# A change to a kernel

A Trainium2 kernel in raw Bass. Each change is traced through the code before it is run; then its result is given, and at the end why.

## The inputs

From the reference program:

~~~python
D_MODEL = 1024
BATCH = 1
SEQ = 2048
DEPTH = 1
DEC_BATCH = 8
DEC_SEQ = 1
PAST_LEN = 1024
PAGE_SIZE = 128
A_HEADS = 4
A_HEAD_DIM = 64
IDX_HEADS = 8
IDX_DIM = 32
TOPK_MAX = 256
Q_BLOCK = 128
DN_HEADS = 4
DN_HEAD_DIM = 64
DN_CONV = 4
SSM_HEADS = 8
SSM_HEAD_DIM = 64
SSM_GROUPS = 2
SSM_STATE = 128
SSM_CONV = 4
CHUNK = 64
MEM_LEN = 256
X_HEADS = 4
X_HEAD_DIM = 64
D_FF = 11 * D_MODEL // 4
FFN_CONV = 3
EPS = 1e-6
A_W = A_HEADS * A_HEAD_DIM
DN_W = DN_HEADS * DN_HEAD_DIM
SSM_W = SSM_HEADS * SSM_HEAD_DIM
SSM_CONV_CH = SSM_W + 2 * SSM_GROUPS * SSM_STATE
MIX_W = A_W + DN_W + SSM_W
X_W = X_HEADS * X_HEAD_DIM
IN_SIZES = (A_W, A_W, A_W, IDX_HEADS * IDX_DIM, IDX_DIM, IDX_HEADS,
            3 * DN_W, DN_HEADS, DN_HEADS, DN_W,
            SSM_W, SSM_CONV_CH, SSM_HEADS)
N_IN = 3 * A_W + IDX_HEADS * IDX_DIM + IDX_DIM + IDX_HEADS + 4 * DN_W + 2 * DN_HEADS + SSM_W + SSM_CONV_CH + SSM_HEADS
kernel_name = 'hybrid_dsa_deltanet_ssd_step'
~~~

The reference program's inputs, by name, type and shape:

~~~text
x_prompt: float32 [1, 2048, 1024]
x_sample: float32 [8, 1, 1024]
cache_k: float32 [1, 80, 128, 4, 64]
cache_v: float32 [1, 80, 128, 4, 64]
cache_idx_k: float32 [1, 80, 128, 32]
state_dn_conv: float32 [1, 8, 3, 768]
state_dn: float32 [1, 8, 4, 64, 64]
state_ssm_conv: float32 [1, 8, 3, 1024]
state_ssm: float32 [1, 8, 8, 64, 128]
state_ffn_conv: float32 [1, 8, 2, 2816]
cache_mem_k: float32 [1, 8, 256, 4, 64]
cache_mem_v: float32 [1, 8, 256, 4, 64]
page_table: int32 [8, 8]
mem_prompt: float32 [1, 256, 1024]
g_pre_mix: float32 [1, 1024]
w_in: float32 [1, 1024, 3640]
dn_conv_w: float32 [1, 4, 768]
dn_a_log: float32 [1, 4]
dn_dt_bias: float32 [1, 4]
dn_norm_g: float32 [1, 64]
ssm_conv_w: float32 [1, 4, 1024]
ssm_conv_b: float32 [1, 1024]
ssm_a_log: float32 [1, 8]
ssm_dt_bias: float32 [1, 8]
ssm_d: float32 [1, 8]
ssm_norm_g: float32 [1, 512]
w_out: float32 [1, 1024, 1024]
g_post_mix: float32 [1, 1024]
g_pre_x: float32 [1, 1024]
w_xq: float32 [1, 1024, 256]
w_xk: float32 [1, 1024, 256]
w_xv: float32 [1, 1024, 256]
w_xo: float32 [1, 256, 1024]
g_post_x: float32 [1, 1024]
g_pre_ffn: float32 [1, 1024]
w_gate: float32 [1, 1024, 2816]
w_up: float32 [1, 1024, 2816]
ffn_conv_w: float32 [1, 3, 2816]
w_down: float32 [1, 2816, 1024]
g_post_ffn: float32 [1, 1024]
~~~

## The kernel

This version passes the check below. Parts that the changes do not touch are left out, as marked.

~~~python
from contextlib import ExitStack
import numpy as np
import concourse.bass as bass
from concourse import mybir
F32 = mybir.dt.float32
F32R = mybir.dt.float32r
BF16 = mybir.dt.bfloat16
I32 = mybir.dt.int32
U32 = mybir.dt.uint32
ALU = mybir.AluOpType
ACT = mybir.ActivationFunctionType
AX = mybir.AxisListType
# ... lines 13 to 15 left out
KT = D // P
# ... lines 17 to 30 left out
FF = 2816
FT = FF // P
# ... lines 33 to 50 left out
def wait(eng, sem, value):
    if not (isinstance(value, int) and value <= 0):
        eng.wait_ge(sem, value)
def turns(eng, lo, hi, body):
# ... lines 55 to 57 left out
    if (hi - lo) // 2 > 1:
        with eng.Fori(lo // 2, hi // 2) as k:
# ... lines 60 to 64 left out
class Link:
    def __init__(self, eng, sem, base=0):
        self.eng, self.sem, self.base, self.n = eng, sem, base, 0
    def __call__(self, ins):
        self.n += 1
        ins.then_inc(self.sem, 1)
        self.eng.wait_ge(self.sem, self.base + self.n)
class Scope(ExitStack):
# ... lines 73 to 75 left out
    def sb(self, name, shape, dt=F32, side="left"):
        return self.enter_context(self.nc.sbuf_tensor(f"{self.name}_{name}", shape, dt, side=side))
    def sb_twin(self, name, shape):
        with self.nc.sbuf_tensor(f"{self.name}_{name}", shape, F32) as whole:
# ... lines 80 to 101 left out
def split_weights(pool, N, i):
# ... lines 103 to 106 left out
    pool.tensor_tensor(N["w_lo"][:, i.u], a, hi.bitcast(F32), ALU.subtract).then_inc(N["c_split"], 1)
def stage_norm_project(nc, A, N, hn_all):
    with Scope(nc, "np") as s:
# ... lines 110 to 130 left out
        c_hi, c_lo, c_whi, c_wlo = s.sem("hi"), s.sem("lo"), s.sem("whi"), s.sem("wlo")
# ... lines 132 to 134 left out
        with nc.Block() as block:
            @block.sync
            def _(sp):
                sp.dma_start(ident[:], A["ident"]).then_inc(c_const, 16)
                sp.dma_start(gain[:], A["g_pre_mix"]).then_inc(c_const, 16)
                def load(i):
                    wait(sp, c_norm, i.t - 1)
                    sp.dma_start(x[:, i.u], A["x"][i.t]).then_inc(c_x[i.u], 16)
                def store(i):
                    sp.wait_ge(c_out, 4 * i.t + 4)
                    sp.dma_start(A["tm"][i.t], out[:, i.u]).then_inc(c_store[i.u], 16)
                    sp.dma_start(A["v_out"][i.t], out[:, i.u, 0:256]).then_inc(c_store[i.u], 16)
                def body(i):
                    load(i)
                    store(i.back(2))
                turns(sp, 0, 2, load)
                for k in range(KT):
                    sp.dma_start(w[:, k], A["w_tm"][:, k, 0:TM_S]).then_inc(c_w[k], 16)
                sp.dma_start(w_s[:], A["w_tm"][:, :, TM_S:TM_W]).then_inc(c_ws, 16)
                turns(sp, 2, 4, body)
                turns(sp, 4, NT, body)
                for u in range(2):
                    sp.dma_start(N["w"][:, u], A["w_fm"][u]).then_inc(N["c_w"][u], 16)
                turns(sp, NT - 2, NT, store)
            @block.gpsimd
            def _(pool):
                pool.memset(N["one"][:], 1.0).then_inc(N["c_one"], 1)
                pool.wait_ge(N["c_one"], 1)
                for u in range(2):
                    split_weights(pool, N, Turn(0, u))
            @block.scalar
            def _(act):
# ... lines 167 to 174 left out
                def split(i):
                    act.wait_ge(c_hT, i.t * 2 + 2)
                    wait(act, c_mm, (i.t - 1) * 3)
                    act.activation(hi[:, i.u], hT[:, i.u], ACT.Copy).then_inc(c_hi, 1)
# ... lines 179 to 203 left out
            def _(dve):
# ... lines 205 to 212 left out
                def gained(i):
                    wait(dve, c_kept, i.t - 1)
                    wait(dve, c_lo, i.t - 1)
# ... lines 216 to 221 left out
                def split(i):
                    dve.wait_ge(c_hi, i.t + 1)
                    dve.tensor_tensor(lo[:, i.u], hT[:, i.u], hi[:, i.u].bitcast(F32), ALU.subtract).then_inc(c_lo, 1)
# ... lines 225 to 232 left out
                for k in range(KT):
                    dve.wait_ge(c_whi, k + 1)
                    dve.tensor_tensor(w_lo[:, k], w[:, k], w_hi[:, k].bitcast(F32), ALU.subtract).then_inc(c_wlo, 1)
# ... lines 236 to 239 left out
            def _(pe):
# ... lines 241 to 246 left out
                def project(i, first=False):
                    pe.wait_ge(c_lo, i.t + 1)
# ... lines 249 to 274 left out
def stage_feature_projection(nc, A, N, hn_all, hn_lo):
    with Scope(nc, "fp") as s:
# ... lines 277 to 285 left out
        c_hi, c_lo, c_split = s.sem("hi"), s.sem("lo"), N["c_split"]
# ... lines 287 to 291 left out
        with nc.Block() as block:
            @block.sync
            def _(sp):
# ... lines 295 to 328 left out
            def _(act):
# ... lines 330 to 353 left out
                for at, n in chunks:
                    act.activation(hn_hi[:, :, at:at + n], hn_all[:, :, at:at + n],
                                   ACT.Copy).then_inc(c_hi, 1)
# ... lines 357 to 366 left out
            def _(dve):
                dve.memset(raw[:, :, 0:3], 0.0).then_inc(c_zero, 1)
                for c, (at, n) in enumerate(chunks):
                    dve.wait_ge(c_hi, c + 1)
                    dve.tensor_tensor(hn_lo[:, :, at:at + n], hn_all[:, :, at:at + n],
                                      hn_hi[:, :, at:at + n].bitcast(F32), ALU.subtract).then_inc(c_lo, 1)
                def body(i):
                    link = Link(dve, c_dve, 3 * i.t)
                    dve.wait_ge(c_raw, 5 * i.t + 5)
                    wait(dve, c_store[i.u], 16 * i.k)
                    new = raw[:, i.u, 3 + SEQ:3 + NTOK]
                    dve.tensor_scalar(acc[:, i.u, 0:SEQ], raw[:, i.u, 3:3 + SEQ], taps(i.t, 3), None, ALU.mult)
                    link(dve.tensor_scalar(acc[:, i.u, SEQ:], new, taps(i.t, 3), None, ALU.mult))
                    for j in (2, 1, 0):
                        old = extra[:, i.t, 8 + NB * j:8 + NB * (j + 1)]
                        a, b = acc[:, i.u, 0:SEQ], acc[:, i.u, SEQ:]
                        dve.scalar_tensor_tensor(a, raw[:, i.u, j:j + SEQ], taps(i.t, j), a, ALU.mult, ALU.add)
                        ins = dve.scalar_tensor_tensor(b, old, taps(i.t, j), b, ALU.mult, ALU.add)
                        link(ins) if j else ins.then_inc(c_conv, 1)
                dve.wait_ge(c_extra, 16)
                turns(dve, 0, 2, body)
                turns(dve, 2, NC, body)
                for t in range(NA):
                    for c, (at, n) in enumerate(chunks):
                        dve.wait_ge(c_top, 5 * t + c + 1)
                        dve.tensor_tensor(half[:, 1, at:at + n], raw[:, (NC + t) % 2, 3 + at:3 + at + n],
                                          half[:, 0, at:at + n].bitcast(F32), ALU.subtract).then_inc(c_sub, 1)
            @block.tensor
            def _(pe):
                def body(i, first=False):
                    pe.wait_ge(c_split, 2 * i.t + 2)
                    for c, (at, n) in enumerate(chunks):
                        if first:
                            pe.wait_ge(c_lo, c + 1)
                        else:
                            pe.wait_ge(c_raw, 5 * (i.t - 1) + c + 1)
                        split_matmul(pe, ps[:, c, 0:n], [
                            (w_hi[:, i.u, bass.ts(k, P)], w_lo[:, i.u, bass.ts(k, P)],
                             hn_hi[:, k, at:at + n], hn_lo[:, k, at:at + n]) for k in range(KT)]).then_inc(c_mm, 1)
                body(Turn(0, 0), first=True)
                turns(pe, 1, FM, body)
            @block.gpsimd
            def _(pool):
                steps = sorted(Halves.SUM_STEPS) + [FM]
                for lo, hi in zip(steps, steps[1:]):
                    Halves.sum_step(pool, A, N["c_sum"], lo)
                    turns(pool, lo, hi, lambda i: split_weights(pool, N, i))
G_IW, G_BETA, G_DT, G_G, G_A = 0, 8, 12, 20, 24
class Steps:
# ... lines 416 to 423 left out
    def wait(self, eng, t, name):
        wait(eng, self.sem, self.at(t, name))
# ... lines 426 to 431 left out
class Recurrences:
# ... lines 433 to 484 left out
    def work(self, pool, step):
# ... lines 486 to 500 left out
        elif step == 3:
            pool.wait_ge(self.c_d, 2)
            link(pool.tensor_tensor(self.vn[:], self.v[:], self.vn[:], ALU.subtract))
# ... lines 504 to 538 left out
def stage_scan(nc, A, gates, masks, sel):
    with Scope(nc, "sn") as s:
# ... lines 541 to 571 left out
        H = s.sb("H", [SN, SH, SP])
# ... lines 573 to 585 left out
        py = Steps(s.sem("pe_ssd_out"), "flipy")
# ... lines 587 to 609 left out
        with nc.Block() as block:
            @block.sync
            def _(sp):
# ... lines 613 to 657 left out
            def _(pool):
# ... lines 659 to 662 left out
                def first_T(t):
# ... lines 664 to 667 left out
                    gi.done(pool.tensor_tensor(T[:], heads(m(M_ID), 4), T[:], ALU.subtract), "T")
                def first_TT(t):
# ... lines 670 to 673 left out
                    gi.done(pool.tensor_tensor(TT[:, t % 2], heads(m(M_ID), 4), TT[:, t % 2], ALU.subtract), "TT")
# ... lines 675 to 743 left out
            def _(act):
# ... lines 745 to 831 left out
            def _(dve):
# ... lines 833 to 841 left out
                def update_T(t, l):
                    pl.wait(dve, t, f"y{l}")
                    vl.done(dve.tensor_tensor(T[:], T[:], four(b_a), ALU.subtract), f"T{l}")
                def update_TT(t, l):
                    pl.wait(dve, t, f"yt{l}")
                    vl.done(dve.tensor_tensor(TT[:, t % 2], TT[:, t % 2], four(b_b), ALU.subtract), f"TT{l}")
# ... lines 848 to 858 left out
                def decays(t):
# ... lines 860 to 863 left out
                    vh.done(dve.tensor_tensor(dec[:], four(b_d), bcast(gcs[:, 0:4], P), ALU.subtract), "dec")
                    vh.done(dve.tensor_tensor(gcs[:, 24:36], gcs[:, 12:24], gcs[:, 0:12], ALU.subtract), "diff")
# ... lines 866 to 887 left out
                def right_side(t):
                    pt.wait(dve, t, "ks")
                    gb.wait(dve, t, "bv")
                    for h in range(4):
                        ins = dve.scalar_tensor_tensor(rhs[:, h], (b_c, b_d)[h % 2][:, bass.ts(h // 2, DD)], eb[:, h:h + 1],
                                                       bv[:, h], ALU.mult, ALU.subtract)
# ... lines 894 to 929 left out
                def ssd_decay(t):
# ... lines 931 to 933 left out
                    for g, bank in enumerate((b_1, b_2)):
                        vq.done(dve.tensor_tensor(df[:, g * HP:(g + 1) * HP], four(bank),
                                                  bcast(gcs[:, 4 + g * HP:4 + (g + 1) * HP], P), ALU.subtract), f"df{g}")
# ... lines 937 to 1081 left out
            def _(pe):
# ... lines 1083 to 1309 left out
def stage_index(nc, A, gates, masks, score):
    with Scope(nc, "ix") as s:
# ... lines 1312 to 1349 left out
        with nc.Block() as block:
            @block.sync
            def _(sp):
# ... lines 1353 to 1405 left out
            def _(pe):
# ... lines 1407 to 1448 left out
            def _(act):
                act.dma_start(fm[:, 0:NC], A["conv"][:, :, SEQ:NTOK].rearrange("c p b -> p c b")).then_inc(c_fm, 16)
                act.dma_start(fm[:, NC:], A["a_fm"][0:4, :, SEQ:NTOK].rearrange("c p b -> p c b")).then_inc(c_fm, 16)
                act.preload_act_table_set(LOG_EXP)
                act.wait_ge(c_in, 32)
                act.activation(eb[:], raw[:, :, 8:12], ACT.Exp, scale=-1.0)
                act.activation(na[:], par[:, 12:24], ACT.Exp).then_inc(c_a, 1)
                act.wait_ge(c_v, 2)
                act.activation(e[:], e[:], ACT.Exp, scale=-1.0).then_inc(c_a, 1)
                act.wait_ge(c_v, 4)
                act.activation(l[:], w_[:], ACT.Ln).then_inc(c_a, 1)
                for i, (c0, size) in enumerate(flips):
                    act.wait_ge(c_flip, i + 1)
                    act.activation(tm[:, c0:c0 + size].rearrange("b c p -> b (c p)"), ps[i][0:NB, 0:size * P],
                                   ACT.Copy).then_inc(c_tm, 1)
                for at, (n, h) in enumerate(items):
                    if at - 4 in sample_at:
                        j = sample_at[at - 4]
                        b, (to, size) = j // 3, schunks[j % 3]
                        act.wait_ge(c_smm, j + 1)
                        act.activation(rs[rows_of(b), b // 2, to:to + size], ps[RING + j % 2][rows_of(b), 0:size],
                                       ACT.Relu).then_inc(c_srel, 1)
                    w = units[n][2]
                    act.wait_ge(c_mm, at + 1)
                    wait(act, c_acc, at - RING + 1)
                    act.activation(rel[:, at % RING, 0:w], ps[at % RING][:, 0:w], ACT.Relu).then_inc(c_rel, 1)
            @block.vector
            def _(dve):
# ... lines 1477 to 1488 left out
                link(dve.tensor_scalar(w_[:], w_[:], 1.0, 1e-30, ALU.subtract, ALU.max))
# ... lines 1490 to 1531 left out
class Selection:
# ... lines 1533 to 1541 left out
    def buffers(self, s):
        self.junk = s.sb("junk", [P, 2, SEQ], BF16)
        self.low = s.sb("low", [P, P * (SEL[HERE - 1] + 1)], BF16)
# ... lines 1545 to 1568 left out
    def count_here(self, dve, n):
# ... lines 1570 to 1572 left out
        dve.tensor_scalar(self.low[:, 0:src.shape[1]], src, self.fb[:, n:n + 1].bitcast(F32), None, ALU.is_ge, ALU.add,
# ... lines 1574 to 1595 left out
def threshold_ops(dve, link, sel, junk, lo, carry, ties, thr, room, c_near, c_tie):
# ... lines 1597 to 1625 left out
    link(dve.scalar_tensor_tensor(room[:], cnt[:], 2.0, ties[:], ALU.mult, ALU.subtract))
    link(dve.tensor_tensor(room[:], room[:], sel.target[:, 1], ALU.subtract))
# ... lines 1628 to 1632 left out
def mask_ops(dve, link, s, dst, eq, cum, thr, room, steps=range(5)):
    for step in steps:
# ... lines 1635 to 1642 left out
        else:
            link(dve.tensor_scalar(dst, dst, 1.0, MASKED, ALU.subtract, ALU.mult))
def stage_attend(nc, A, R, masks, sel, score, thr, room):
    with Scope(nc, "at") as s:
# ... lines 1647 to 1678 left out
        parts = [[(k0, min(CHUNK, P * (b + 1) - k0)) for k0 in range(0, P * (b + 1), CHUNK)] for b, _ in units]
# ... lines 1680 to 1684 left out
        with nc.Block() as block:
            @block.sync
            def _(sp):
# ... lines 1688 to 1719 left out
            def _(pe):
# ... lines 1721 to 1778 left out
            def _(act):
                act.preload_act_table_set(LOG_EXP)
                def exp(n):
                    b, h = units[n]
                    w = P * (b + 1)
                    act.wait_ge(c_max, n + 1)
                    wait(act, c_o, b - 1)
                    act.activation(L[:, n % 3, 0:w], L[:, n % 3, 0:w], ACT.Exp, scale=AD ** -0.5,
                                   bias=nm[:, n % 3:n % 3 + 1], accum_out=rs[:, b % 2, h:h + 1]).then_inc(c_exp, 1)
                act.wait_ge(c_near, 1)
                for n in range(NSEL):
                    src = block_of(score, n)
                    p, w = src.shape
                    wait(act, c_tie, n - 1)
                    act.activation(junk_2[0:p, n % 2, 0:w], src, ACT.Sign, bias=sel.nfb[0:p, n:n + 1].bitcast(F32),
                                   accum_out=ties[0:p, n:n + 1]).then_inc(c_tie, 1)
                for n, to in enumerate(("mkT", "mv")):
                    act.wait_ge(c_mk, n + 1)
                    act.activation(R[to][:], p_of[n][:], ACT.Copy).then_inc(c_mcp, 1)
                exp(0)
                for n in range(len(units)):
                    if n + 1 < len(units):
                        exp(n + 1)
                    for c, (k0, w) in enumerate(parts[n]):
                        j = first[n] + c
                        act.wait_ge(c_tp, j + 1)
                        wait(act, c_pv, j - 2)
                        act.activation(pT[:, j % 3, 0:w // P], p_t[j % 3][:, 0:w // P], ACT.Copy).then_inc(c_pT, 1)
            @block.vector
            def _(dve):
# ... lines 1809 to 1861 left out
def stage_mix(nc, A, R, hn_all):
    with Scope(nc, "mc") as s:
# ... lines 1864 to 1892 left out
        AT, N = PT - 2, PT + 1
# ... lines 1894 to 1945 left out
        with nc.Block() as block:
            @block.sync
            def _(sp):
# ... lines 1949 to 2036 left out
            def _(act):
# ... lines 2038 to 2123 left out
            def _(pool):
                pool.memset(K[:, NPG], 0.0)
                pool.memset(V[:, NPG, 0:AH * AD], 0.0)
                pool.memset(V[:, :, AH * AD:], 1.0).then_inc(c_zero, 1)
                pool.memset(Q, 0.0)
                pool.memset(oTs[:, :, NB:], 0.0).then_inc(c_zero, 1)
                for step in range(15):
                    rec.work(pool, step)
            @block.vector
            def _(dve):
# ... lines 2134 to 2249 left out
                def page_shift(b):
                    dve.wait_ge(c_over, b + 1)
                    dve.tensor_tensor(lt[:, b % 2], lt[:, b % 2], heads(p_b, T), ALU.subtract).then_inc(c_high, 1)
# ... lines 2253 to 2350 left out
            def _(pe):
# ... lines 2352 to 2539 left out
class Halves:
    SPANS = [(0, 344), (688, 344), (1376, 340)]
    A11, A12, A21, A22 = range(4)
    S2, S1, S3, S4 = range(4)
    ORDER = 7
# ... lines 2545 to 2552 left out
                 18: [(S4, "w_quarter", A12, True)]}
    @staticmethod
    def tokens(p, half):
        at, n = Halves.SPANS[p]
        return slice(at + half * n, at + half * n + n)
    @staticmethod
    def sum_step(pool, A, c_sum, t):
        if t not in Halves.SUM_STEPS:
            return
        before = sum(len(v) for k, v in Halves.SUM_STEPS.items() if k < t)
        wait(pool, c_sum, 16 * before)
        rows = lambda ap: ap.rearrange("f p n -> (f p n)").rearrange("(r c) -> r c", c=2048)
        for to, of, n, add in Halves.SUM_STEPS[t]:
            dst, src = rows(A["w_sum"][to]), rows(A[of][n])
            if add:
                pool.dma_start(dst, src, accum_op=ALU.add, max_dma_last_dim=8192).then_inc(c_sum, 16)
            else:
                pool.dma_start(dst, src).then_inc(c_sum, 16)
def stage_ffn_up(nc, A, hn, F, c_sum):
    with Scope(nc, "fu") as s:
        H, HK, O = Halves.SPANS[0][1], KT // 2, Halves.ORDER
        G = HK * P
        LAST = len(Halves.SPANS) - 1
        FIRST = Halves.GROUPS[0][1]
        UNITS = len(Halves.SPANS) * FT
        val, v_lo = s.sb_twin("v", [P, O, HK, H])
        v_hi = s.sb("v_hi", [P, O, HK, H], F32R)
        w0, w1, w2 = s.sb("w0", [P, 2, 3, G]), s.sb("w1", [P, 2, G]), s.sb("w2", [P, 2, G])
        w_hi, w_lo = s.sb("w_hi", [P, O, G], F32R), s.sb("w_lo", [P, O, G], F32R)
        extra = s.sb("extra", [P, FT, FFN_EXTRA])
        tail = s.sb("tail", [P, FT, 2 + NB])
        raw = s.sb("raw", [P, 2, 2 + 2 * H])
        up = s.sb("up", [P, 2 * H])
        u3 = s.sb("u3", [P, H])
        acc = s.sb("acc", [P, NPAD - Halves.SPANS[LAST][0]])
        ps = [s.ps(f"m{o}", [P, CHUNK]) for o in range(O)]
        c_w_one = s.sems("w_one", FIRST)
        c_w0, c_w1, c_w2 = s.sems("w0", 2), s.sem("w1"), s.sem("w2")
        c_extra, c_store, c_tail, c_zero = s.sem("extra"), s.sem("store"), s.sem("tail"), s.sem("zero")
        c_hi, c_lo = s.sems("hi", 3), s.sems("lo", 3)
        c_vsum, c_vhi, c_vlo = s.sems("vsum", O), s.sems("vhi", O), s.sems("vlo", O)
        c_prod, c_ea, c_ed = s.sem("prod"), s.sem("out_act"), s.sem("out_dve")
        c_conv, c_act, c_mul, c_dve, c_keep = s.sem("conv"), s.sem("act"), s.sem("mul"), s.sem("dve"), s.sem("keep")
        taps = lambda f, j: extra[:, f, j:j + 1]
        unit = lambda i: (i // FT, i % FT, i % 2)
        span = lambda i: Halves.SPANS[i // FT]
        opens = lambda i: i % FT == 0
        closes = lambda i: (i + 1) % FT == 0 and i + 1 < UNITS
        done_0 = lambda i: i + FIRST
        PLAIN = {0: (0, 0), 1: (1, 0), 6: (1, 1)}
        SLOT = {3: (0, 0), 2: (0, 1), 5: (1, 0), 4: (1, 1)}
        def quarter(p, k, half):
            return hn[:, k * HK:(k + 1) * HK, Halves.tokens(p, half)]
        def moving(p, o):
            n = Halves.SPANS[p][1]
            if o in PLAIN:
                return quarter(p, *PLAIN[o])
# ... lines 2610 to 2631 stand in the diff
        def high_of(g):
            at, n = Halves.GROUPS[g]
            return w_hi[:, at:at + n]
        def low_of(g):
            at, n = Halves.GROUPS[g]
            return w_lo[:, at:at + n]
        with nc.Block() as block:
            @block.sync
            def _(sp):
                def load(i, g, sem):
                    at, n = Halves.GROUPS[g]
                    for o in range(at, at + n):
                        name, which = Halves.SOURCE[o]
                        sp.dma_start(factors(i, g)[:, o - at], A[name][which, i % FT]).then_inc(sem or c_w_one[o], 16)
                def load_0(i):
                    if i < UNITS:
                        if i >= 2:
                            sp.wait_ge(c_lo[0], done_0(i - 2))
                        load(i, 0, c_w0[i % 2])
                def load_1(i):
                    if i < UNITS:
                        wait(sp, c_lo[1], i)
                        load(i, 1, c_w1)
                def load_2(i):
                    if i < UNITS:
                        wait(sp, c_lo[2], i)
                        load(i, 2, c_w2)
                def store(i):
                    p, f, u = unit(i)
                    at, n = span(i)
                    wide = NPAD - at if p == LAST else 2 * n
                    sp.wait_ge(c_mul, i + 1)
                    sp.dma_start(A["act"][f, :, at:at + wide], acc[:, 0:wide]).then_inc(c_store, 16)
                sp.wait_ge(c_sum, 16 * sum(len(v) for v in Halves.SUM_STEPS.values()))
                load(0, 0, None)
                load_1(0)
                load_2(0)
                load_0(1)
                sp.dma_start(extra[:], A["ffn_extra"]).then_inc(c_extra, 16)
                for i in range(UNITS):
                    load_1(i + 1)
                    load_0(i + 2)
                    if i == UNITS - FT + 2:
                        for o in range(O):
                            sp.wait_ge(c_vlo[o], len(Halves.SPANS))
                    if i >= UNITS - FT + 2:
                        F.begin(sp, A, i - (UNITS - FT + 2))
                    if i:
                        store(i - 1)
                    load_2(i + 1)
                store(UNITS - 1)
                sp.wait_ge(c_keep, UNITS)
                sp.dma_start(A["ffn_tail"].rearrange("f p n -> p f n"), tail[:]).then_inc(c_tail, 16)
                sp.wait_ge(c_store, 16 * UNITS)
                sp.wait_ge(c_tail, 16)
            @block.tensor
            def _(pe):
                def product(i, o):
                    n = span(i)[1]
                    split_matmul(pe, ps[o][:, 0:n], [(w_hi[:, o, bass.ts(k, P)], w_lo[:, o, bass.ts(k, P)], v_hi[:, o, k, 0:n],
                                                      v_lo[:, o, k, 0:n]) for k in range(HK)]).then_inc(c_prod, 1)
                for i in range(UNITS):
                    p, f, u = unit(i)
                    before = 7 * (i - 1)
                    free = [(c_ea, i), (c_ed, before + 2), None, (c_ed, before + 5), None, (c_ed, before + 6), (c_ed, before + 7)]
                    for o in range(O):
                        if o < FIRST:
                            pe.wait_ge(c_lo[0], done_0(i) if i else o + 1)
                        elif o < 5:
                            pe.wait_ge(c_lo[1], i + 1)
                        else:
                            pe.wait_ge(c_lo[2], i + 1)
                        if opens(i):
                            pe.wait_ge(c_vlo[o], p + 1)
# ... lines 2706 to 2731 stand in the diff
                    if i < UNITS:
                        act.wait_ge(c_w0[i % 2], 48 * ((i + 1) // 2))
                        wait(act, c_prod, O * (i - 1) + 3)
                        act.activation(high_of(0), factors(i, 0), ACT.Copy).then_inc(c_hi[0], 1)
                def high_first(o):
                    act.wait_ge(c_w_one[o], 16)
                    act.activation(w_hi[:, o], w0[:, 0, o], ACT.Copy).then_inc(c_hi[0], 1)
                def high_1(i):
                    if i < UNITS:
                        act.wait_ge(c_w1, 32 * (i + 1))
                        wait(act, c_prod, O * (i - 1) + 5)
                        act.activation(high_of(1), factors(i, 1), ACT.Copy).then_inc(c_hi[1], 1)
                def high_2(i):
                    act.wait_ge(c_w2, 32 * (i + 1))
                    wait(act, c_prod, O * i)
                    act.activation(high_of(2), factors(i, 2), ACT.Copy).then_inc(c_hi[2], 1)
                def moving_high(p, o):
                    n = Halves.SPANS[p][1]
                    wait(act, c_prod, O * (p * FT - 1) + o + 1)
                    if o not in PLAIN:
                        act.wait_ge(c_vsum[o], p + 1)
                    act.activation(v_hi[:, o, :, 0:n], moving(p, o), ACT.Copy).then_inc(c_vhi[o], 1)
                def first(i):
                    n = span(i)[1]
                    act.wait_ge(c_prod, O * i + 1)
                    act.activation(raw[:, i % 2, 2:2 + n], ps[0][:, 0:n], ACT.Copy).then_inc(c_ea, 1)
                def carry_in(i):
                    p, f, u = unit(i)
                    wait(act, c_conv, i - 1)
                    if p:
                        act.wait_ge(c_keep, i - FT + 1)
                        act.activation(raw[:, u, 0:2], tail[:, f, 0:2], ACT.Copy)
                def carry_out(i):
                    p, f, u = unit(i)
                    end = 2 + 2 * span(i)[1]
                    m = 2 + NB if p == LAST else 2
                    act.wait_ge(c_conv, i + 1)
                    act.activation(tail[:, f, 0:m], raw[:, u, end - m:end], ACT.Copy).then_inc(c_keep, 1)
                def silu(i):
                    act.wait_ge(c_conv, i + 1)
                    m = 2 * span(i)[1]
                    act.activation(acc[:, 0:m], acc[:, 0:m], ACT.Silu).then_inc(c_act, 1)
                moving_high(0, 0)
                high_first(0)
                moving_high(0, 1)
# ... lines 2777 to 2784 stand in the diff
                act.wait_ge(c_zero, 1)
                for i in range(UNITS):
                    p = (i + 1) // FT
                    high_2(i)
                    if opens(i) and i:
                        moving_high(i // FT, 6)
                    carry_in(i)
                    first(i)
                    if closes(i):
                        moving_high(p, 0)
                        moving_high(p, 1)
                    if i >= 1:
                        carry_out(i - 1)
                        silu(i - 1)
                    high_0(i + 1)
                    if closes(i):
                        moving_high(p, 2)
                        moving_high(p, 3)
                    high_1(i + 1)
                    if closes(i):
                        moving_high(p, 4)
                        moving_high(p, 5)
                carry_out(UNITS - 1)
                silu(UNITS - 1)
            @block.vector
# ... lines 2810 to 2816 stand in the diff
                    dve.tensor_tensor(dst, a, b, op).then_inc(c_ed, 1)
                def outputs(i):
                    u, n = i % 2, span(i)[1]
                    return raw[:, u, 2:2 + n], raw[:, u, 2 + n:2 + 2 * n], up[:, 0:n], up[:, n:2 * n], u3[:, 0:n]
                def joins_6_2(i):
                    g1, g2 = outputs(i)[0:2]
                    q = [ps[o][:, 0:span(i)[1]] for o in range(O)]
                    dve.wait_ge(c_ea, i + 1)
                    join(i, 2, q[2], g1, g2, ALU.subtract)
                    join(i, 1, q[1], g1, g1, ALU.add)
                def joins_7_5(i):
                    g1, g2, u1, u2, t = outputs(i)
                    q = [ps[o][:, 0:span(i)[1]] for o in range(O)]
                    dve.wait_ge(c_ed, 7 * i + 1)
                    join(i, 4, g2, q[4], t, ALU.subtract)
                    dve.wait_ge(c_ed, 7 * i + 3)
                    join(i, 3, q[3], t, u2, ALU.add)
                    join(i, 3, q[3], g2, g2, ALU.add)
                def join_4(i):
                    u1, t = outputs(i)[2], outputs(i)[4]
                    join(i, 5, ps[5][:, 0:span(i)[1]], t, u1, ALU.add)
                def join_3(i):
                    g2 = outputs(i)[1]
                    dve.wait_ge(c_ed, 7 * i + 5)
                    join(i, 6, ps[6][:, 0:span(i)[1]], g2, g2, ALU.subtract)
                def conv(i):
                    p, f, u = unit(i)
                    link = Link(dve, c_dve, 2 * i)
                    n = 2 * span(i)[1]
                    end = p == LAST
                    m = n - NB if end else n
                    dve.wait_ge(c_ed, 7 * i + 7)
                    wait(dve, c_store, 16 * i)
                    if end and opens(i):
                        dve.memset(acc[:, n:NPAD - span(i)[0]], 0.0)
                    a, b = acc[:, 0:m], acc[:, m:n]
                    for j in (2, 1, 0):
                        old = raw[:, u, 2 + m:2 + n] if j == 2 else extra[:, f, 4 + NB * j:4 + NB * (j + 1)]
                        if j == 2:
                            ins = dve.tensor_scalar(a, raw[:, u, j:j + m], taps(f, j), None, ALU.mult)
                        else:
                            ins = dve.scalar_tensor_tensor(a, raw[:, u, j:j + m], taps(f, j), a, ALU.mult, ALU.add)
                        if end and j == 2:
                            ins = dve.tensor_scalar(b, old, taps(f, j), None, ALU.mult)
                        elif end:
                            ins = dve.scalar_tensor_tensor(b, old, taps(f, j), b, ALU.mult, ALU.add)
                        link(ins) if j else ins.then_inc(c_conv, 1)
                def mul(i):
                    m = 2 * span(i)[1]
                    dve.wait_ge(c_act, i + 1)
                    dve.tensor_tensor(acc[:, 0:m], acc[:, 0:m], up[:, 0:m], ALU.mult).then_inc(c_mul, 1)
                def low_first(o):
                    dve.wait_ge(c_hi[0], o + 1)
                    dve.tensor_tensor(w_lo[:, o], w0[:, 0, o], w_hi[:, o].bitcast(F32), ALU.subtract).then_inc(c_lo[0], 1)
                moving_sum(dve, 0, 3)
                moving_sum(dve, 0, 2)
                moving_low(dve, 0, 0)
                low_first(0)
                moving_low(dve, 0, 1)
                low_first(1)
# ... lines 2877 to 2905 stand in the diff
    H = S // 2
    GROUPS = [(0, 1), (1, 3), (3, 6), (6, 10), (10, 15), (15, S)]
    def __init__(self, s, hn, hn_lo):
        H, rest = self.H, FT - self.S
        at = [H * D, H * D + self.RING * H * P]
        at += [at[-1] + rest * D, at[-1] + rest * D + rest * P]
        flat, flat_lo = (t[:].rearrange("p k n -> p (k n)") for t in (hn, hn_lo))
        self.w, self.w_lo = (t[:, 0:at[0]].rearrange("p (f n) -> p f n", n=D) for t in (flat, flat_lo))
        self.a, self.a_lo = (t[:, at[0]:at[1]].rearrange("p (r f n) -> p r f n", f=H, n=P) for t in (flat, flat_lo))
        self.w_rest = flat[:, at[1]:at[2]].rearrange("p (f n) -> p f n", n=D)
        self.a_rest = flat[:, at[2]:at[3]].rearrange("p (f n) -> p f n", n=P)
        self.x = flat[:, at[3]:at[3] + D]
        self.c_w, self.c_in = s.sems("dw", len(self.GROUPS)), s.sems("da", self.RING)
        self.c_rest, self.c_ar, self.c_x = s.sem("drest"), s.sem("dar"), s.sem("dx")
    def begin(self, sp, A, n):
        if n == 0:
            self.load_a(sp, A, 0)
        elif n <= self.H:
            self.load_w(sp, A, n - 1)
        elif n == self.H + 1:
            self.load_a(sp, A, 1)
        elif n == self.H + 2:
            sp.dma_start(self.w_rest, A["w_down"][:, self.S:FT]).then_inc(self.c_rest, 16)
        elif n == self.H + 3:
            sp.dma_start(self.x, A["x2"][0]).then_inc(self.c_x, 16)
    def load_w(self, sp, A, f):
        sp.dma_start(self.w[:, f], A["w_down"][:, f]).then_inc(self.c_w[self.group_of(f)], 16)
    def group_of(self, f):
        return [g for g, (lo, hi) in enumerate(self.GROUPS) if lo <= f < hi][0]
    def weight_wait(self, f):
        g = self.group_of(f)
        lo, hi = self.GROUPS[g]
        return self.c_w[g], 16 * (hi - lo) if hi <= self.H else 16
    def load_a(self, sp, A, j):
        t, u = j // 2, j % 2
        sp.dma_start(self.a[:, j % self.RING], A["act"][u * self.H:u * self.H + self.H, :, bass.ts(t, P)]
                     .rearrange("f p n -> p f n")).then_inc(self.c_in[j % self.RING], 16)
def stage_ffn_down(nc, A, F):
    with Scope(nc, "fd") as s:
        S, RING = F.S, F.RING
        H, rest = S // 2, FT - S
        w1, w1_lo = s.sb_twin("w1", [P, H, D])
        w_hi = [s.sb(f"w_hi{u}", [P, H, D], F32R) for u in range(2)]
        w32, w_lo = [F.w, w1[:]], [F.w_lo, w1_lo[:]]
        a32, a_lo = F.a, F.a_lo
        a_hi = s.sb("a_hi", [P, RING, H, P], F32R)
        w_rest, a_rest, x = F.w_rest, F.a_rest, F.x
        y = s.sb("y", [P, D])
        st = s.sb("st", [P, 1])
        eps = s.sb("eps", [P, 1])
        ps = s.ps("o", [P, 2, 2, CHUNK])
        g_post = s.ps("g", [P, 2, CHUNK])
        groups = F.GROUPS
        c_w, c_in, c_x, c_rest, c_ar = F.c_w, F.c_in, F.c_x, F.c_rest, F.c_ar
        c_st, c_g, c_gain = s.sem("st"), s.sem("g"), s.sem("gain")
        c_whi, c_wlo, c_ahi, c_alo = s.sem("whi"), s.sem("wlo"), s.sem("ahi"), s.sem("alo")
        c_mm, c_s, c_v, c_eps = s.sem("mm"), s.sem("s"), s.sem("v"), s.sem("eps")
        N = 2 * NT
        with nc.Block() as block:
            @block.sync
            def _(sp):
                def load_a(j):
                    wait(sp, c_mm, j - RING + 1)
                    F.load_a(sp, A, j)
                def load_w(g):
                    lo, hi = groups[g]
                    sp.dma_start(w1[:, lo - H:hi - H], A["w_down"][:, lo:hi]).then_inc(c_w[g], 16)
                def load_rest(t):
                    wait(sp, c_mm, 2 * t)
                    sp.dma_start(a_rest, A["act"][S:FT, :, bass.ts(t, P)].rearrange("f p n -> p f n")).then_inc(c_ar, 16)
                load_w(4)
                load_w(5)
                load_rest(0)
                load_a(2)
                sp.dma_start(y[:], A["g_post_ffn"]).then_inc(c_g, 16)
                for t in range(NT):
                    for j in (2 * t + 3, 2 * t + 4):
                        if j < N:
                            load_a(j)
                    if t + 1 < NT:
                        load_rest(t + 1)
                    sp.wait_ge(c_v, 2 * t + 2)
                    sp.dma_start(A["y"][t], y[:]).then_inc(c_st, 16)
                    if t + 1 < NT:
                        sp.dma_start(x, A["x2"][t + 1]).then_inc(c_x, 16)
                sp.wait_ge(c_st, 16 * NT)
            @block.tensor
            def _(pe):
                for j in range(N):
                    t, u = j // 2, j % 2
                    pe.wait_ge(c_alo, j + 1)
                    if u == 0:
                        wait(pe, c_v, 2 * (t - 1))
                    for i in range(H):
                        f = u * H + i
                        if t == 0:
                            pe.wait_ge(c_wlo, f + 1)
                        for c in range(2):
                            n = bass.ts(c, CHUNK)
                            pe.matmul(ps[:, t % 2, c], a_hi[:, j % RING, i], w_hi[u][:, i, n], start=f == 0, stop=False)
                            pe.matmul(ps[:, t % 2, c], a_hi[:, j % RING, i], w_lo[u][:, i, n], start=False, stop=False)
                            last = pe.matmul(ps[:, t % 2, c], a_lo[:, j % RING, i], w_hi[u][:, i, n], start=False,
                                             stop=False)
                    if u == 1:
                        if t == 0:
                            pe.wait_ge(c_rest, 16)
                        pe.wait_ge(c_ar, 16 * (t + 1))
                        for i in range(rest):
                            for c in range(2):
                                last = pe.matmul(ps[:, t % 2, c], a_rest[:, i], w_rest[:, i, bass.ts(c, CHUNK)], start=False,
                                                 stop=i == rest - 1)
                    last.then_inc(c_mm, 1)
            @block.scalar
            def _(act):
# ... lines 3020 to 3053 left out
            def _(dve):
                dve.memset(eps[:], EPS).then_inc(c_eps, 1)
                def split(j):
                    dve.wait_ge(c_ahi, j + 1)
                    dve.tensor_tensor(a_lo[:, j % RING], a32[:, j % RING], a_hi[:, j % RING].bitcast(F32),
                                      ALU.subtract).then_inc(c_alo, 1)
# ... lines 3060 to 3067 left out
                for f in range(S):
                    dve.wait_ge(c_whi, f + 1)
                    dve.tensor_tensor(w_lo[f // H][:, f % H], w32[f // H][:, f % H], w_hi[f // H][:, f % H].bitcast(F32),
                                      ALU.subtract).then_inc(c_wlo, 1)
# ... lines 3072 to 3081 left out
def program(nc, A):
    with Scope(nc, "all") as keep:
# ... lines 3084 to 3087 left out
        with Scope(nc, "h1") as s:
            hn, hn_lo = s.sb_twin("hn", [P, KT, NPAD])
            N = {"out": s.sb("out", [P, 2, TM_W]), "store": s.sems("store", 2)}
# ... lines 3091 to 3120 left out
_SCRATCH = {"halves": (2, NA, P, SEQ), "tm": (NT, P, TM_W), "conv": (NC, P, NTOK), "g_dn": (2, NB, DH), "g_ss": (2, NB, SH), "r_qkv": (3, NB, 256), "r_x": (NB, 512), "r_qk": (NB, 512), "s_row": (NB, W_S), "s_par": (2, NB),
            "r_bc": (NB, SG, 4, 2, SN), "mixT": (NT, P, KT, P),
            "o_dn": (NB * DH, DD), "ys": (NB, 512), "x2": (NT, P, D), "act": (FT, P, NPAD),
            "w_sum": (4, FT, P, KT // 2 * P)}
_OUTS = {"y": (NT, P, D), "a_fm": (NA, P, NTOK), "v_out": (NT, P, 256), "tail": (NC, P, 3 + NB),
         "dn_state": (P, 2, DD), "dn_state_s": (P, DD, 16), "ssm_state": (SN, SH, SP),
         "ssm_state_s": (P, 32, SN), "ffn_tail": (FT, P, 2 + NB), "mem_k": (P, 2, MEM), "mem_v": (P, 2, 256),
         "kept_dn": (NB, 2, 3 * 256), "kept_ssm": (NB, 2, 1024), "kept_ffn": (NB, 1, FF)}
def arrange(i):
# ... lines 3130 to 3199 left out
    wg = _np.zeros((2, 2, FT, P, D // 2), f)
    ex = _np.zeros((P, FT, FFN_EXTRA), f)
    for i, n in enumerate(("w_gate", "w_up")):
        wg[i] = L[n].reshape(2, KT // 2, P, FT, P).transpose(0, 3, 2, 1, 4).reshape(2, FT, P, D // 2)
    ex[:, :, 0:3] = L["ffn_conv_w"].reshape(3, FT, P).transpose(2, 1, 0)
    ex[:, :, 4:20] = L["state_ffn_conv"].reshape(NB, 2, FT, P).transpose(3, 2, 1, 0).reshape(P, FT, 16)
    a["ffn_extra"] = ex
    a["w_quarter"] = wg.reshape(4, FT, P, D // 2)
# ... lines 3208 to 3252 left out
~~~

## The check

Each version is built for the chip and then run in the instruction-level simulator with its race detector on. The run must end, and the outputs must be finite and agree with the reference within bounds. A version can fail by a data race, a semaphore race, a deadlock, NaN or inf, wrong values, a read of memory that it has not written, or a refusal by the build. The simulator fills memory that was never written with NaN and refuses most reads of bytes that still belong to an earlier tile.

## Change 1, to the kernel above

~~~diff
--- before.py
+++ after.py
@@ -2610,22 +2610,22 @@
             if p:
                 return quarter(p - 1, *SLOT[o])[:, :, 0:n]
             return val[:, o, :, 0:n]
-        def moving_sum(eng, p, o):
+        def moving_sum(dve, p, o):
             a, b = {3: (quarter(p, 0, 1), quarter(p, 0, 0)), 2: (quarter(p, 1, 1), moving(p, 3)),
                     5: (quarter(p, 1, 0), moving(p, 2)), 4: (quarter(p, 1, 1), quarter(p, 0, 1))}[o]
             if o == 2:
-                eng.wait_ge(c_vsum[3], p + 1)
+                dve.wait_ge(c_vsum[3], p + 1)
             if o == 5:
-                eng.wait_ge(c_vsum[2], p + 1)
-            eng.tensor_tensor(moving(p, o), a, b, ALU.subtract).then_inc(c_vsum[o], 1)
-        def moving_low(eng, p, o):
+                dve.wait_ge(c_vsum[2], p + 1)
+            dve.tensor_tensor(moving(p, o), a, b, ALU.subtract).then_inc(c_vsum[o], 1)
+        def moving_low(dve, p, o):
             n = Halves.SPANS[p][1]
-            eng.wait_ge(c_vhi[o], p + 1)
+            dve.wait_ge(c_vhi[o], p + 1)
             if o == 2 and p == 0:
-                eng.wait_ge(c_vsum[5], 1)
+                dve.wait_ge(c_vsum[5], 1)
             if o == 3 and p == 0:
-                eng.wait_ge(c_vsum[2], 1)
-            eng.tensor_tensor(v_lo[:, o, :, 0:n], moving(p, o), v_hi[:, o, :, 0:n].bitcast(F32),
+                dve.wait_ge(c_vsum[2], 1)
+            dve.tensor_tensor(v_lo[:, o, :, 0:n], moving(p, o), v_hi[:, o, :, 0:n].bitcast(F32),
                               ALU.subtract).then_inc(c_vlo[o], 1)
         def factors(i, g):
             return (w0[:, i % 2], w1[:], w2[:])[g]
@@ -2706,26 +2706,6 @@
                         if free[o] is not None:
                             wait(pe, *free[o])
                         product(i, o)
-            @block.gpsimd
-            def _(pool):
-                def low(i):
-                    pool.wait_ge(c_hi[0], done_0(i))
-                    pool.tensor_tensor(low_of(0), factors(i, 0), high_of(0).bitcast(F32), ALU.subtract).then_inc(c_lo[0], 1)
-                moving_sum(pool, 0, 4)
-                moving_low(pool, 0, 3)
-                moving_low(pool, 0, 4)
-                for i in range(1, UNITS):
-                    p, f, u = unit(i)
-                    low(i)
-                    if opens(i):
-                        moving_low(pool, p, 2)
-                        moving_low(pool, p, 3)
-                        moving_low(pool, p, 5)
-                    if p < LAST and f in (4, 6, 8, 10):
-                        if f == 4:
-                            for o in range(O):
-                                pool.wait_ge(c_vlo[o], p + 1)
-                        moving_sum(pool, p + 1, {4: 3, 6: 2, 8: 5, 10: 4}[f])
             @block.scalar
             def _(act):
                 def high_0(i):
@@ -2777,8 +2757,8 @@
                 high_first(1)
                 moving_high(0, 2)
                 high_first(2)
+                high_1(0)
                 moving_high(0, 3)
-                high_1(0)
                 moving_high(0, 4)
                 moving_high(0, 5)
                 moving_high(0, 6)
@@ -2810,7 +2790,7 @@
             def _(dve):
                 dve.memset(raw[:, :, 0:2], 0.0).then_inc(c_zero, 1)
                 def low(i, g):
-                    dve.wait_ge(c_hi[g], i + 1)
+                    dve.wait_ge(c_hi[g], done_0(i) if g == 0 else i + 1)
                     dve.tensor_tensor(low_of(g), factors(i, g), high_of(g).bitcast(F32), ALU.subtract).then_inc(c_lo[g], 1)
                 def join(i, o, a, b, dst, op):
                     dve.wait_ge(c_prod, O * i + o + 1)
@@ -2877,29 +2857,46 @@
                 moving_sum(dve, 0, 5)
                 moving_low(dve, 0, 2)
                 low_first(2)
+                moving_sum(dve, 0, 4)
+                moving_low(dve, 0, 3)
                 low(0, 1)
-                moving_low(dve, 0, 5)
+                moving_low(dve, 0, 4)
                 for i in range(UNITS):
-                    p = (i + 1) // FT
+                    p, f, u = unit(i)
                     joins_6_2(i)
+                    if i == 0:
+                        moving_low(dve, 0, 5)
                     low(i, 2)
                     if i >= 1:
                         mul(i - 1)
                     if opens(i):
-                        moving_low(dve, i // FT, 6)
+                        moving_low(dve, p, 6)
                     if closes(i):
-                        moving_low(dve, p, 0)
-                        moving_low(dve, p, 1)
+                        moving_low(dve, p + 1, 0)
+                        moving_low(dve, p + 1, 1)
                     joins_7_5(i)
+                    if i + 1 < UNITS:
+                        low(i + 1, 0)
+                    if closes(i):
+                        moving_low(dve, p + 1, 2)
                     join_4(i)
+                    if closes(i):
+                        moving_low(dve, p + 1, 3)
                     if i + 1 < UNITS:
                         low(i + 1, 1)
                     if closes(i):
-                        moving_low(dve, p, 4)
+                        moving_low(dve, p + 1, 4)
                     join_3(i)
+                    if closes(i):
+                        moving_low(dve, p + 1, 5)
                     if i == 0:
                         dve.wait_ge(c_extra, 16)
                     conv(i)
+                    if p < LAST and f in (4, 6, 8, 10):
+                        if f == 4:
+                            for o in range(O):
+                                dve.wait_ge(c_vlo[o], p + 1)
+                        moving_sum(dve, p + 1, {4: 3, 6: 2, 8: 5, 10: 4}[f])
                 mul(UNITS - 1)
 class DownFirst:
     S, RING = 20, 3
~~~

### Trace

1. The diff, hunk by hunk.
 - `moving_sum` and `moving_low`: the parameter `eng` becomes `dve`. Touches `val`/`v_lo`, `hn` quarters, `c_vsum`, `c_vhi`, `c_vlo`.
 - The `gpsimd` block is removed: `low(i, 0)` for i≥1, sum 4, lows 3 and 4 of span 0, lows 2, 3, 5 of later spans, later sums.
 - Scalar prologue: `high_1(0)` moves ahead of `moving_high(0, 3)`.
 - Vector `low`: the threshold for g=0 is `done_0(i)`.
 - Vector prologue and loop: every removed item is inserted; `p` becomes `i // FT`, with `p + 1` at closes.

2. Is each removed item present once? Prologue: sums 3, 2, 5, 4; lows 0, 1, 2, 3, 4. Low 5 is at i=0 after `joins_6_2`, low 6 at opens. At closes: 0, 1 / 2 / 3 / 4 / 5 with `p + 1`. `c_vlo[o]` therefore reaches 1 in span 0, 2 and 3 later, matching `pe.wait_ge(c_vlo[o], p + 1)`. At i=21 (FT=22) p is 0, so `p + 1`=1; the old `(i + 1)//FT` gave the same. The pool waits (`c_hi[0]`, `c_vhi`, `c_vsum`, `c_vlo`) travel with the items.

3. Does the count of `c_lo[0]` hold? `low_first` gives 1, 2, 3; `low(i+1, 0)` then makes i+4, which is `done_0(i+1)`. Range: i+1 from 1 to UNITS-1=65, as `range(1, UNITS)` did. `c_hi[0]` gets three from `high_first` and one per `high_0`, so `done_0(i)` is the exact producer of the high part.

4. Can `low(i+1, 0)` overwrite `w_lo[:, 0:3]` under the matmuls? It waits `c_hi[0] >= i+4`; that increment follows `wait(act, c_prod, O * (i - 1) + 3)` taken with argument i+1, so 7i+3 products are complete, including o=0, 1, 2 of unit i. For i=0 that is 3. Closed. The w0 slot reload waits `c_lo[0] >= done_0(i - 2)`, the reader of that same slot.

5. Prologue trip, for deadlock. Scalar: mh0, hf0, mh1, hf1, mh2 (needs vsum[2]), hf2, h1(0), mh3, mh4 (vsum[4]), mh5 (vsum[5]), mh6. Vector: sums 3, 2, ml0, lf0, ml1, lf1, sum 5, ml2, lf2, sum 4, ml3, low(0,1), ml4.
 - mh2 needs only sum 2, issued first. Sum 4 follows lf2, which needs hf2, ahead of mh4. `high_1(0)` needs `c_w1 >= 32`; `load_1(0)` waits on `wait(sp, c_lo[1], 0)`, skipped. No cycle.

6. Do in-place lows destroy a sum's input in span 0? If `sb_twin` places `val` and `v_lo` on the same bytes (its body is left out), `v_lo[:, 2]` overwrites what sum 5 reads and `v_lo[:, 3]` what sum 2 reads. ml2 waits `c_vsum[5] >= 1`, ml3 waits `c_vsum[2] >= 1`; both sums are earlier on Vector. Scalar's reads of `val` are covered by `c_vhi`. Sum 4 reads only `hn` quarters, and writes `val[:, 4]` before mh4 and ml4.

7. Unit 0 in the loop. `joins_6_2(0)` needs c_ea=1 and c_prod=3. Scalar reaches `first(0)` after its prologue and `high_2(0)` (c_w2 32, product threshold 0). Products 0 to 2 need lo[0]=1..3 and vlo 0..2, all from the Vector prologue. Then ml5 needs mh5, done in Scalar's prologue. `low(0,2)` needs `high_2(0)`. Product 5 then has lo[2]=1 and vlo[5]=1; product 6 gets vlo[6] at opens. `joins_7_5(0)` needs products up to 4: lo[1]=1, vlo[3], vlo[4] are from the prologue. `low(1,0)` needs `high_0(1)`: c_w0[1]=48 from `load_0(1)` without a wait, and products ≥3. Runs.

8. Middle unit i. Tensor's o<3 waits lo[0] ≥ i+3, produced in Vector trip i-1; o=3, 4 waits lo[1] ≥ i+1, trip i-1; o=5, 6 waits lo[2] ≥ i+1, trip i before `joins_7_5`. SP trip i-1 issues `load_0(i+1)` after lo[0] ≥ i+2, made in Vector trip i-2, so w0 for `low(i+1,0)` is not behind a later event. SP trip i issues `load_1(i+1)` after lo[1] ≥ i+1 from trip i-1. `load_2(i)` is in SP trip i-1 behind `store(i-2)`, whose `mul(i-2)` is in Vector trip i-1. `conv(i)` needs `store(i-1)`, preceded in SP by lo[0] ≥ i+3 (trip i-1) and c_mul ≥ i (`mul(i-1)`, earlier in this trip). Closed.

9. Closing unit i=21, the tightest interleave. Scalar: first, mh0, mh1, carry_out, silu(20), high_0(22), mh2, mh3, high_1(22), mh4, mh5. Vector: joins_6_2, low(21,2), mul(20), ml0, ml1, joins_7_5, low(22,0), ml2, join_4, ml3, low(22,1), ml4, join_3, ml5, conv. The order of demands equals Scalar's order. Scalar's product demands rise 7i+1 to 7i+6; product 5 needs lo[2], already made by Vector, and `c_ed` values of unit 20. mh2 to mh5 need vsum ≥ 2, made at f=6, 4, 10, 8. No cycle.
 - Is `v_lo[:, o]` still being read? `moving_high(p, o)` waits `O * (p * FT - 1) + o + 1`, with p=1 being 147+o+1, product o of unit 21. ml waits on it through `c_vhi`.

10. Later sums. At i=4 Vector waits `c_vlo[o] >= 1` for all seven; low 6 was issued at i=0, so its own queue satisfies this. Sums for span 1 overwrite `quarter(0, ...)`, whose readers (mh, ml 0/1/6, the span-0 sums) are all covered by those seven. At i=26 the same holds with 2; `moving(1, o)` for o = 2 to 5 lives in span-0 tokens, and the readers of `quarter(1)` are covered by those seven waits, so the sums for span 2 overwrite nothing still wanted. Sum 2 waits `c_vsum[3]`, sum 5 waits `c_vsum[2]`, so the same-engine read-after-write has its semaphore; by the Trainium skill's VectorE page DRAIN alone does not protect it.
 - Span 2, width 340: `p < LAST` stops further sums; `F.begin` at i=46 waits `c_vlo[o] >= 3`, last made at i=44 (low 6).

11. Do inserted operations break the join counts? `c_ed` is incremented only by joins, whose order is unchanged: 2, 4, 1, 1 increments against thresholds 7i+1, 7i+3, 7i+5, 7i+7. Inserted ones write `w_lo`, `v_lo`, `val` or `hn`, never `raw`, `up`, `u3`, `acc`. `Link(dve, c_dve, 2 * i)` is untouched.

12. Legality: fp32 subtracts over SBUF with F32R outputs, a form Vector already ran in `low_first`. No new buffer, no PSUM operand on a wrong engine. Names `p`, `f`, `u` are bound before use. No pool program is left here; `c_sum` is waited on by SP only, and `stage_ffn_down` prints no pool work either.

13. Forecast: no fault found. The riskiest new access is `low(i + 1, 0)` writing `w_lo[:, 0:3]` midway through unit i; `wait(act, c_prod, O * (i - 1) + 3)` behind `c_hi[0]` closes it. The merged Vector order matches Scalar's at closes, so a deadlock is not expected. The version should pass.

Verdict before the run: it passes the check (chance of passing: 93 in 100).

### Result

The version passed the check. It also gave the right result on a Trainium2 chip.

## Why change 1 passed

A near version deadlocked:

~~~text
DeadlockException: Deadlock detected!
simulate(): machine quiescent with 12 timeline(s) still parked — deadlock:
  Core 0: DVE waits for an instruction of its own.
  The program has branches, so an instruction said to be still to come may never run.
  Core 0: DVE is stuck at I-32633 (TensorTensor, kernel.py:2628): fu_s_vsum5 (Sem136) is 0 and must be >= 1. DVE I-32638 (TensorTensor, kernel.py:2620) would add 1, but comes 3 instructions after this wait, on the same engine; 2 more instructions would add to it.
[cut]
~~~

From that version to this one:

~~~diff
--- before.py
+++ after.py
@@ -2855,8 +2855,8 @@
                 moving_low(dve, 0, 1)
                 low_first(1)
+                moving_sum(dve, 0, 5)
                 moving_low(dve, 0, 2)
                 low_first(2)
                 moving_sum(dve, 0, 4)
-                moving_sum(dve, 0, 5)
                 moving_low(dve, 0, 3)
                 low(0, 1)
~~~

Vector executes its instructions in program order, and `moving_low(dve, 0, 2)` contains `if o == 2 and p == 0:` followed by `dve.wait_ge(c_vsum[5], 1)`. The only first increment of `c_vsum[5]` comes from `moving_sum(dve, 0, 5)` on that same queue. The sum must therefore be issued before the low part. In this version it is: `moving_sum(dve, 0, 5)` stands directly above `moving_low(dve, 0, 2)`, as it did before the change.

The near version put sum 5 after `moving_sum(dve, 0, 4)`. Its message states the result: `fu_s_vsum5 (Sem136) is 0 and must be >= 1`, and the instruction that would add 1 "comes 3 instructions after this wait, on the same engine". The two further increments it mentions fit the sums for spans 1 and 2.

The wait likely guards memory: sum 5 reads `moving(p, 2)`, and `sb_twin`, whose body is left out, probably lets `v_lo[:, 2]` share those bytes. Deleting the wait instead was not run.

The rest of the merge holds because at `closes(i)` Vector takes its low parts in the order in which Scalar makes the high parts, and `low(i + 1, 0)` sits behind `wait(act, c_prod, O * (i - 1) + 3)` through `c_hi[0]`. The deciding rule, a wait whose only producer comes later on the same in-order queue never ends, is given by the message and the code.

The trace in hindsight. The forecast was right. Step 6 decided it: it names ml2's wait on `c_vsum[5]` and places sum 5 earlier on Vector.
Step 5, "mh2 needs only sum 2, issued first": sum 3 is issued first, and sum 2 waits for it.
Step 9, "The order of demands equals Scalar's order": not for `mul(20)`, which Vector puts before ml0 and ml1 while Scalar issues `silu(20)` after mh0 and mh1. This is harmless, since mh0 and mh1 wait only for products 0 and 1 of unit 21.
Step 11, "2, 4, 1, 1 increments": the joins give 2, 3, 1, 1, in total 7; its thresholds 7i+1, 7i+3, 7i+5, 7i+7 are right.
Step 12, "with F32R outputs": printed only for `w_hi`, `w_lo` and `v_hi`; the type of `v_lo` is left out, and the sums write `val` or `hn`.
Step 6's shared bytes rest on the left-out body of `sb_twin`. The pass settles the doubts about progress and build legality; the chip run also gave the right result.

To carry over. When two engines' instruction streams are merged into one, check for every semaphore wait whose producer is now on the same queue that the producer is issued before the wait.
